# A change to a kernel

A Trainium2 kernel in Tile for eight cores. Each change is traced through the code before it is run; then its result is given, and at the end why.

## The inputs

From the reference program:

~~~python
D_MODEL = 1024
BATCH = 1
SEQ = 512
DEPTH = 2
HEAD_DIM = 64
NA_HEADS = 8
DIFF_HEADS = 4
GQA_Q_HEADS = 8
GQA_KV_HEADS = 2
BRANCH_WIDTH = 512
N_BRANCHES = 3
D_FF = 2816
GRID_W = 64
NA_WIN_ROWS = 8
NA_WIN_COLS = 16
WINDOW = 128
BLOCK = 128
T5_BUCKETS = 32
T5_MAX_DIST = 128
T5_HEADS = DIFF_HEADS + GQA_Q_HEADS
NEG_INF = -1e30
EPS = 1e-6
PROJ_SPLITS = (
    NA_HEADS * HEAD_DIM, NA_HEADS * HEAD_DIM, NA_HEADS * HEAD_DIM,
    DIFF_HEADS * 2 * HEAD_DIM, DIFF_HEADS * 2 * HEAD_DIM, DIFF_HEADS * 2 * HEAD_DIM,
    GQA_Q_HEADS * HEAD_DIM, GQA_KV_HEADS * HEAD_DIM, GQA_KV_HEADS * HEAD_DIM,
)
W_IN_COLS = sum(PROJ_SPLITS)
PROJ_OFFSETS = tuple(sum(PROJ_SPLITS[:i + 1]) for i in range(len(PROJ_SPLITS) - 1))
kernel_name = "hybrid_parallel_gated_encoder"
_drawn_inputs = setup_float32
def setup_float32(seed: int = 0) -> dict:
    key = jax.random.key(0)
    ks = jax.random.split(key, 16)
    def nrm(k, shape, scale):
        return jax.random.normal(k, shape, jnp.float32) * scale
    return {
        "x": nrm(ks[0], (BATCH, SEQ, D_MODEL), 1.0),
        "w_in": nrm(ks[1], (DEPTH, D_MODEL, W_IN_COLS), D_MODEL ** -0.5),
        "w_branch": nrm(ks[2], (DEPTH, N_BRANCHES, BRANCH_WIDTH, D_MODEL), BRANCH_WIDTH ** -0.5),
        "w_gate": nrm(ks[3], (DEPTH, D_MODEL, N_BRANCHES * D_MODEL), D_MODEL ** -0.5),
        "b_gate": nrm(ks[4], (DEPTH, N_BRANCHES * D_MODEL), 0.02),
        "w_o": nrm(ks[5], (DEPTH, D_MODEL, D_MODEL), D_MODEL ** -0.5),
        "norm_g": 1.0 + nrm(ks[6], (DEPTH, 3, D_MODEL), 0.02),
        "final_g": 1.0 + nrm(ks[7], (D_MODEL,), 0.02),
        "ffn_w_gate": nrm(ks[8], (DEPTH, 2, D_MODEL, D_FF), D_MODEL ** -0.5),
        "ffn_w_up": nrm(ks[9], (DEPTH, 2, D_MODEL, D_FF), D_MODEL ** -0.5),
        "ffn_w_down": nrm(ks[10], (DEPTH, 2, D_FF, D_MODEL), D_FF ** -0.5),
        "na_rpb": nrm(ks[11], (DEPTH, NA_HEADS, 2 * NA_WIN_ROWS - 1, 2 * NA_WIN_COLS - 1), 0.1),
        "diff_lambda": nrm(ks[12], (DEPTH, 4, HEAD_DIM), 0.1),
        "diff_subln_g": 1.0 + nrm(ks[13], (DEPTH, 2 * HEAD_DIM), 0.02),
        "gqa_sink": nrm(ks[14], (DEPTH, GQA_Q_HEADS), 0.5),
        "rel_bias_table": nrm(ks[15], (T5_BUCKETS, T5_HEADS), 0.1),
    }
def setup_float32(seed=0):
    import zlib
    import numpy as np
    out = dict(_drawn_inputs(seed))
    spreads = {}
    factors = {'b_gate': 8.0,
     'final_g': 2.855,
     'na_rpb': 6.242,
     'diff_lambda': 2.699,
     'diff_subln_g': 4.578,
     'gqa_sink': 8.0}
    for name, (base, spread) in spreads.items():
        noise = np.random.default_rng([zlib.crc32(name.encode()), seed]).standard_normal(out[name].shape)
        drawn = base * np.exp(spread * noise) if base else spread * noise
        out[name] = __import__('jax').numpy.asarray(drawn.astype(out[name].dtype))
    for name, factor in factors.items():
        out[name] = (out[name] * factor).astype(out[name].dtype)
    return out
def setup_inputs():
    return {k: jnp.asarray(v).astype(jnp.bfloat16) for k, v in setup_float32(0).items()}
~~~

## The kernel

This version passes the check below. Parts that the changes do not touch are left out, as marked.

~~~python
import math
import ml_dtypes
import numpy as np
from concourse import bass, mybir
BF = mybir.dt.bfloat16
F32 = mybir.dt.float32
ALU = mybir.AluOpType
ACT = mybir.ActivationFunctionType
GROUPS = [list(range(8))]
# ... lines 10 to 17 stand in the diff
    return {
        "final_g": (a,),
        "ffn_w_gate": (None, None, None, a),
        "ffn_w_up": (None, None, None, a),
        "ffn_w_down": (None, None, a, None),
        "w_branch": (None, None, None, a),
# ... lines 24 to 47 left out
def kernel(tc, ins, outs):
    nc = tc.nc
    v, sc, gp, te, sy = nc.vector, nc.scalar, nc.gpsimd, nc.tensor, nc.sync
# ... lines 51 to 59 left out
    with (
        tc.sbuf_pool(name="wts", bufs=1) as wp,
        tc.sbuf_pool(name="keep", bufs=1) as kp,
        tc.sbuf_pool(name="work", bufs=2) as sp,
        tc.psum_pool(name="ps", bufs=8) as pp,
        tc.manual_schedule(engines={ET.PE, ET.DVE, ET.Activation, ET.SP}),
    ):
        def psum(dtype=F32, n=512):
            return pp.tile([128, n], dtype, tag="ps", name="ps")
        def bc_cols(ap, n):
# ... lines 70 to 78 stand in the diff
        grow = kp.tile([8, 128], BF, name="grow")
        sc.dma_start(out=grow[:], in_=ins["norm_g"][0, 0].rearrange("(k p) -> k p", p=128))
        onehot = kp.tile([33, 1024], BF, name="onehot")
        sc.dma_start(out=onehot[:], in_=d_onehot[:, :])
        namask = kp.tile([128, 64], BF, name="namask")
        sc.dma_start(out=namask[:], in_=d_namask[:, :])
        queue = []
        def wdma(out, in_):
            i = sy.dma_start(out=out, in_=in_)
            if len(queue) >= FREE:
                tc.add_manual_dep(
                    i.ins,
                    queue[-DEPTH].ins.name,
                    mybir.DependencyInfo(mybir.DependencyClass.Sync, mybir.DependencyReason.DATA),
# ... lines 93 to 120 stand in the diff
        par = kp.tile([128, 2], F32, name="par")
        sy.dma_start(out=par[:], in_=d_par[bass.ds(pid, 1), :].broadcast_to([128, 2]))
        tabs = kp.tile([33, 2], BF, name="tabs")
        v.memset(tabs[32:33, 0:1], 0.0)
        v.memset(tabs[32:33, 1:2], 1.0)
        sy.dma_start(out=tabs[0:32, 0:1], in_=ins["rel_bias_table"][:, bass.ds(pid // 2, 1)])
        sy.dma_start(out=tabs[0:32, 1:2], in_=ins["rel_bias_table"][:, bass.ds(pid + 4, 1)])
        lamw = kp.tile([128, 2, 4, 64], BF, name="lamw")
        sy.dma_start(
            out=lamw[:],
            in_=ins["diff_lambda"][:, :, :].rearrange("l a d -> (l a d)").unsqueeze(0)
            .broadcast_to([128, 512]).rearrange("p (l a d) -> p l a d", l=2, a=4),
        )
        subg = kp.tile([128, 2], BF, name="subg")
        sy.dma_start(out=subg[:], in_=ins["diff_subln_g"][:, :].rearrange("l p -> p l"))
        bgr = kp.tile([128, 2, 3], BF, name="bgr")
        for l in range(2):
            sy.dma_start(
                out=bgr[:, l, :],
                in_=ins["b_gate"][l].rearrange("(b f) -> f b", b=3)[bass.ds(pid * 128, 128), :],
            )
        sinkr = kp.tile([128, 2], BF, name="sinkr")
        sy.dma_start(out=sinkr[:], in_=ins["gqa_sink"][:, :].rearrange("l o -> o l").broadcast_to([128, 2]))
        win, wgt, wac, wbb, wo = {}, {}, {}, {}, {}
        def load_attn(l, part):
            if part == 0:
                win[l] = wp.tile([128, 8, 768], BF, tag="win", name=f"win{l}")
            w, src = win[l], ins["w_in"][l]
            def col(c0, off, n):
                for k in range(0, 8, 512 // n):
                    wdma(
                        w[:, k : k + 512 // n, c0 : c0 + n],
                        src[k * 128 : (k + 512 // n) * 128, bass.ds(off, n)].rearrange("(k p) m -> p k m", p=128),
                    )
            h, kvh = pid // 2, pid // 4
            if part == 0:
                col(256, h * 128 + 1536, 128)
                col(384, h * 128 + 2048, 128)
                col(0, pid * 64, 64)
                col(64, pid * 64 + 3072, 64)
            else:
                col(128, pid * 64 + 512, 64)
                col(192, kvh * 64 + 3584, 64)
                col(512, pid * 64 + 1024, 64)
                col(576, h * 128 + 2560, 128)
                col(704, kvh * 64 + 3712, 64)
        def load_gate(l):
            g = wp.tile([128, 8, 3, 128], BF, tag="wgt", name=f"wgt{l}")
            for b in range(3):
                for k in range(0, 8, 4):
                    wdma(
                        g[:, k : k + 4, b, :],
                        ins["w_gate"][l][k * 128 : k * 128 + 512, bass.ds(pid * 128 + b * 1024, 128)].rearrange(
# ... lines 174 to 177 left out
        def load_out(l):
            a = wp.tile([128, 8, 128], BF, name=f"wac{l}")
            wdma(a[0:64], ins["w_branch"][l, 0].rearrange("(r p) m -> p r m", p=64))
            wdma(a[64:128], ins["w_branch"][l, 2].rearrange("(r p) m -> p r m", p=64))
            b_ = wp.tile([128, 4, 128], BF, name=f"wbb{l}")
            wdma(b_[:], ins["w_branch"][l, 1].rearrange("(r p) m -> p r m", p=128))
            o = wp.tile([128, 8, 128], BF, name=f"wo{l}")
            for k in range(0, 8, 4):
                wdma(
                    o[:, k : k + 4, :],
                    ins["w_o"][l][k * 128 : k * 128 + 512, :].rearrange("(r p) m -> p r m", p=128),
                )
# ... lines 190 to 199 stand in the diff
        xgo = {}
# ... lines 201 to 206 stand in the diff
            v.tensor_scalar(hg32[:], g32[:], 0.5, None, ALU.mult)
            pt = psum(BF, 1024)
            for b in range(4):
                te.transpose(pt[:, b * 128 : (b + 1) * 128], xin[:, b, :], ident[:])
            for s in range(2):
                sc.copy(xres[s][:], pt[:, s * HT : (s + 1) * HT])
                next_xg(s, 1)
        def next_xg(s, gi):
            t = sp.tile([128, HT], F32, tag=f"xgo{s}", bufs=1, name="xgo")
            v.tensor_scalar(t[:], xres[s][:], g32[:, gi : gi + 1], None, ALU.mult)
            xgo[s] = t
        gk = kp.tile([128, 8], F32, name="gk")
        def first_g():
            ps = psum(BF, 1024)
            te.transpose(ps[:, 0:8], grow[:], ident[0:8, 0:8])
            v.tensor_copy(gk[:], ps[:, 0:8])
        def first(s):
            o = Half()
            def turn_x():
                o.bank = [psum(BF, 1024) for _ in range(2)]
                for k in range(8):
                    for b in range(2):
                        c0 = (k % 4) * HT + b * 128
                        te.transpose(
                            o.bank[k // 4][:, c0 : c0 + 128], xa[s][:, b, k * 128 : (k + 1) * 128], ident[:]
                        )
            def scale_x():
# ... lines 234 to 240 stand in the diff
            def norm_x():
                ss = sp.tile([128, 2], F32, tag=f"rct{s}", bufs=1, name="ss")
                for b in range(2):
                    junk = sp.tile([128, 1024], BF, tag=f"yac{s}", bufs=1, name="junk")
                    sc.activation(junk[:], xa[s][:, b, :], ACT.Square, scale=1.0 / 32, accum_out=ss[:, b : b + 1])
                t = sp.tile([128, 2], F32, tag=f"rcu{s}", bufs=1, name="rcu")
                gp.tensor_scalar(t[:], ss[:], EPS, None, ALU.add)
                o.rc = sp.tile([128, 2], F32, tag=f"rc{s}", name="rc")
                gp.tensor_tensor(o.rc[:], t[:], mhalf[:, 0:2], ALU.pow)
            o.pre, o.red, o.upd, o.ssq = lambda: None, turn_x, scale_x, norm_x
            return o
        def bcasts(stream, items):
            with tc.collective(
                replica_groups=GROUPS, shared_outs=[d for d, *_ in items], sems=len(items), stream=stream
            ) as cc:
                incs = []
                for sem, (d, s_, mode, pat) in zip(cc.sems, items):
                    incs.append(cc.remote_dma_broadcast_einops(d, s_, remote_sem=sem, **{mode: pat}))
                for sem, inc, (d, *_) in zip(cc.sems, incs, items):
                    cc.wait_inc(sem, inc, acquire=[d])
# ... lines 261 to 273 stand in the diff
            o.sq = sp.tile([128, HT], BF, tag=f"sq{s}", bufs=1, name="sq")
            sc.activation(o.sq[:], xres[s][:], ACT.Square)
            if gi < 6:
                next_xg(s, gi + 1)
        def send_q(s, o):
            ps = psum()
            te.matmul(ps[0:1, 0:HT], lhsT=ones[:, 0:1], rhs=o.sq[:], start=True, stop=True)
            row = sp.tile([1, HT], BF, tag=f"row{s}", bufs=1, name="row")
            sc.copy(row[:], ps[0:1, 0:HT])
            o.sg = sp.tile([8, HT], BF, tag=f"sg{s}", bufs=1, name="sg")
            bcasts(f"q{s}", [(o.sg[:], row[:], "repeat", "R p f -> S (R p) f")])
        def rcol(s, o):
            if hasattr(o, "rc"):
                return o.rc
            sg = o.sg
            ps = psum()
            for b in range(2):
                te.matmul(
                    ps[:, b : b + 1], lhsT=sg[:, b * 128 : (b + 1) * 128], rhs=inv[0:8, 0:1], start=True, stop=True
                )
            t = sp.tile([128, 2], F32, tag=f"rct{s}", bufs=1, name="rct")
            v.tensor_scalar(t[:], ps[:, 0:2], EPS, None, ALU.add)
            r = sp.tile([128, 2], F32, tag=f"rc{s}", name="rc")
            gp.tensor_tensor(r[:], t[:], mhalf[:, 0:2], ALU.pow)
            return r
        def rdiag(s, rc):
            dg = sp.tile([128, HT], BF, tag=f"rdg{s}", bufs=1, name="rdg")
            for b in range(2):
                v.tensor_scalar(dg[:, b * 128 : (b + 1) * 128], ident[:], rc[:, b : b + 1], None, ALU.mult)
            return dg
        def rbc(s, dg):
            ps = psum()
            te.matmul(ps[:, 0:HT], lhsT=ones[:], rhs=dg[:], start=True, stop=True)
# ... lines 307 to 378 stand in the diff
                        for j in js:
                            te.matmul(
# ... lines 381 to 390 stand in the diff
                if q == 3:
                    v.tensor_copy(dst[:, 0:HT], db[q][:, 0:HT])
                    sc.copy(dst[:, HT:512], db[q][:, HT:512])
                elif q == 1:
                    v.tensor_copy(dst, db[q][:])
                else:
                    sc.copy(dst, db[q][:])
# ... lines 398 to 403 stand in the diff
                if got is None:
                    return
                o.t4 = sp.tile([128, 4, HT], BF, tag=f"yac{s}", bufs=1, name="t4")
                v.tensor_tensor(o.t4[:], got[:, 0:4, :], got[:, 4:8, :], ALU.add)
            def red():
                if got is None:
                    o.ps = mm()
                    return
                o.ps = psum()
                for r_ in range(4):
                    te.matmul(o.ps[:, 0:HT], lhsT=ident[:], rhs=o.t4[:, r_, :], start=r_ == 0, stop=r_ == 3)
            def upd():
                add_term(s, gi, o, o.ps[:, 0:HT])
            def ssq():
                send_q(s, o)
            o.pre, o.red, o.upd, o.ssq = pre, red, upd, ssq
            return o
        nab, bdt, bgt, neglam, subs, hb, nsink, ebs, nraw = {}, None, None, {}, {}, {}, {}, {}, {}
        t5w = None
        def t5_vectors():
            for which, scr in ((0, scr_d), (1, scr_g)):
                vec = sp.tile([128, 1024], BF, tag=f"md{which}", bufs=1, name="vec")
                tb = tabs[:, which : which + 1].broadcast_to([33, 128])
                for hf in range(2):
                    ps = psum()
                    te.matmul(ps[:], lhsT=tb, rhs=onehot[:, hf * 512 : (hf + 1) * 512], start=True, stop=True)
                    sc.activation(vec[:, hf * 512 : (hf + 1) * 512], ps[:], ACT.Copy, scale=8.0)
                sy.dma_start(out=scr[0 : 128 * 1024].rearrange("(p j) -> p j", j=1024), in_=vec[:])
        def t5_load():
            nonlocal t5w, bgt
            t5w = sp.tile([128, 896], BF, tag="vt", bufs=1, name="bdw")
            sy.dma_start(
                out=t5w[:], in_=scr_d[127 : 127 + 128 * 1023].rearrange("(p j) -> p j", j=1023)[:, 0:896]
            )
            bgt = kp.tile([128, 384], BF, name="bgt")
            sy.dma_start(
                out=bgt[:], in_=scr_g[383 : 383 + 128 * 1023].rearrange("(p j) -> p j", j=1023)[:, 0:384]
            )
        def t5_end():
            nonlocal bdt
            bdt = kp.tile([128, 768], BF, name="bdt")
            v.tensor_scalar(bdt[:], t5w[:, 128:896], par[:, 0:1], None, ALU.mult)
            v.scalar_tensor_tensor(bdt[:], t5w[:, 0:768], par[:, 1:2], bdt[:], ALU.mult, ALU.add)
        def na_store(l):
            sy.dma_start(
                out=scr_n[l][:].rearrange("(r j) -> r j", j=465),
                in_=ins["na_rpb"][l, 0].rearrange("a b -> (a b)").unsqueeze(0).broadcast_to([REP, 465]),
            )
        def na_load(l):
            raw = sp.tile([128, 528], BF, tag=f"yb{l}", bufs=1, name="nraw")
            for up in range(2):
                base = 480 - 31 * up
                sy.dma_start(
                    out=raw[64 * up : 64 * up + 64, 0:498],
# ... lines 458 to 460 left out
        def na_end(l):
            nb = kp.tile([128, 15, 64], BF, name=f"nb{l}")
            for c0 in (0, 31, 62):
                n = min(31, 64 - c0)
                win_ = nraw[l][:, c0 : c0 + 465].rearrange("p (a b) -> p a b", b=31)[:, :, 0:n]
                v.scalar_tensor_tensor(
                    nb[:, :, c0 : c0 + n], win_, 8.0, bc_cols(namask[:, c0 : c0 + n], 15), ALU.mult, ALU.add
                )
            nab[l] = nb
            pr = kp.tile([128, 2, 64], F32, tag="lampr", name="lampr")
            v.tensor_tensor(pr[:], lamw[:, l, 0:4:2, :], lamw[:, l, 1:4:2, :], ALU.mult)
            sm = kp.tile([128, 2], F32, tag="lamsm", name="lamsm")
            v.tensor_reduce(sm[:], pr[:], mybir.AxisListType.X, ALU.add)
            ex = kp.tile([128, 2], F32, tag="lamex", name="lamex")
            sc.activation(ex[:], sm[:], ACT.Exp)
            nl = kp.tile([128, 1], F32, name=f"neglam{l}")
            lam_init = 0.8 - 0.6 * math.exp(-0.3 * l)
            v.scalar_tensor_tensor(nl[:], ex[:, 1:2], -lam_init, ex[:, 0:1], ALU.add, ALU.subtract)
            neglam[l] = nl
            sg_ = kp.tile([128, 1], F32, name=f"subs{l}")
            v.tensor_scalar(sg_[:], subg[:, l : l + 1], 1.0 - lam_init, None, ALU.mult)
            subs[l] = sg_
            h_ = kp.tile([128, 3], F32, name=f"hb{l}")
            v.tensor_scalar(h_[:], bgr[:, l, :], 0.5, None, ALU.mult)
            hb[l] = h_
            ns = kp.tile([128, 1], F32, name=f"nsink{l}")
            v.tensor_scalar(ns[:], sinkr[:, l : l + 1], -1.0, None, ALU.mult)
            nsink[l] = ns
        sx_g = [kp.tile([128, 400], F32, name=f"sxg{t}") for t in range(4)]
        def score_tile(name):
            return sp.tile([128, 512], F32, tag="sx", bufs=4, name=name)
        def ttr(ps, bias, init, out_s):
# ... lines 493 to 511 left out
        def turn(p, dg, nb_, tag, eng=None):
            pt = psum()
# ... lines 514 to 521 left out
            pb = sp.tile([128, 512], BF, tag="pt" + tag, bufs=3, name="pt")
            (eng or sc.copy)(pb[:, 0 : nb_ * 128], pt[:, 0 : nb_ * 128])
            return pb
        def attention(l, inp, pend, next_gi):
# ... lines 526 to 531 left out
            def proj_bank(s, c0):
                bank = psum()
# ... lines 534 to 584 left out
            def gate(s, b):
                ps = psum()
# ... lines 587 to 591 left out
            def gate_out(s, b):
                gr = sp.tile([128, HT], F32, tag="gr", bufs=3, name="gr")
# ... lines 594 to 615 left out
            def turn_diff(e0, g0, e1_, g1):
                pt = psum()
# ... lines 618 to 629 left out
            def pv_diff(ab):
                po = psum()
                for kt in range(4):
                    te.matmul(
# ... lines 634 to 639 left out
                sq = sp.tile([128, 128], BF, tag="dsq", name="dsq")
                ss = sp.tile([128, 1], F32, tag="dss", name="dss")
                sc.activation(sq[:], po[:, 0:128], ACT.Square, scale=128.0**-0.5, accum_out=ss[:])
                t1 = sp.tile([128, 1], F32, tag="dt1", name="dt1")
                gp.tensor_scalar(t1[:], ss[:], EPS, None, ALU.add)
                rd = sp.tile([128, 1], F32, tag="drd", name="drd")
                gp.tensor_tensor(rd[:], t1[:], mhalf[:, 0:1], ALU.pow)
# ... lines 647 to 651 left out
            def sub_dd(po):
                dd = sp.tile([128, 128], BF, tag="ddg", name="ddg")
                v.tensor_scalar(dd[:], ident[:], po[1][:], None, ALU.mult)
                return dd
            def sub_send(s, ob, dd):
                pq = psum()
                te.matmul(pq[:, 0:128], lhsT=ob[:], rhs=dd[:], start=True, stop=True)
                dmsg = sp.tile([128, 128], BF, tag=f"dmsg{s}", bufs=1, name="dmsg")
                sc.activation(dmsg[:], pq[:, 0:128], ACT.Copy, scale=subs[l][:])
                yb = sp.tile([128, 8, 128], BF, tag=f"yb{s}", bufs=1, name="yb")
                bcasts(f"d{s}", [(yb[:], dmsg[:], "repeat", "R p f -> S p R f")])
                return yb
            def pv(py, half, b, pb, k0, nb_):
                r0, c0 = (0, 0) if half == 0 else (64, 192)
                for kt in range(nb_):
                    te.matmul(
                        py[r0 : r0 + 64, b * 128 : (b + 1) * 128],
                        lhsT=vt[:, k0 + kt, c0 : c0 + 64],
# ... lines 670 to 673 left out
            def y_send(s, py):
                ymsg = sp.tile([128, HT], BF, tag=f"ymsg{s}", bufs=1, name="ymsg")
                sc.copy(ymsg[:], py[:, 0:HT])
                yac = sp.tile([128, 8, HT], BF, tag=f"yac{s}", bufs=1, name="yac")
                bcasts(f"y{s}", [(yac[:], ymsg[:], "repeat", "R p f -> S p R f")])
                return yac
            def branches(s, yac, yb):
                pa, pc, pb_ = psum(), psum(), psum()
                for r_ in range(8):
                    te.matmul(
                        pa[:, 0:HT], lhsT=wac[l][0:64, r_, :], rhs=yac[0:64, r_, :], start=r_ == 0, stop=r_ == 7
                    )
                    te.matmul(
                        pc[:, 0:HT], lhsT=wac[l][64:128, r_, :], rhs=yac[64:128, r_, :], start=r_ == 0, stop=r_ == 7
                    )
                for h in range(4):
                    te.matmul(
# ... lines 691 to 697 left out
                for b, ps in ((0, pa), (2, pc), (1, pb_)):
                    m_ = sp.tile([128, HT], F32, tag=f"m{b}", name="m")
                    v.scalar_tensor_tensor(m_[:], tg[s, b][:], 1.0, ps[:, 0:HT], ALU.add, ALU.mult)
                    ms.append(m_)
                    if b == 2:
                        v.tensor_tensor(ms[0][:], ms[0][:], ms[1][:], ALU.add)
                mm = sp.tile([128, HT], BF, tag=f"mm{s}", bufs=1, name="mm")
                v.tensor_tensor(mm[:], ms[0][:], ms[2][:], ALU.add)
                md = sp.tile([128, 8, HT], BF, tag=f"md{s}", bufs=1, name="md")
                bcasts(f"m{s}", [(md[:], mm[:], "repeat", "R p f -> S p R f")])
                return md
            def out_mm(md):
                ps = psum()
                for r_ in range(8):
                    te.matmul(ps[:, 0:HT], lhsT=wo[l][:, r_, :], rhs=md[:, r_, :], start=r_ == 0, stop=r_ == 7)
                return ps
            proj(0, pend)
            if pend:
                pend.red()
            keep_kd(0)
            if pend:
                pend.upd()
            values(0)
            keep_qd(0)
            keep_kac(0)
            keep_qa(0)
# ... lines 724 to 733 stand in the diff
            e1, e2, e3, e4 = psum(), psum(), psum(), psum()
            s_diff(e1[:, 0:256], 0, 0, 0, 256)
            s_diff(e2[:, 0:256], 0, 1, 0, 256)
            s_na(e1[:, 256:512], 0, 0, 256)
            s_gqa(e2[:, 256:512], 0, 0, 256)
            s_na(e3[:, 0:256], 1, 0, 256)
            s_gqa(e4[:, 0:256], 1, 0, 256)
            xd = [score_tile("sxd") for _ in range(2)]
            xn = [score_tile("sxn") for _ in range(2)]
            nd0 = ttr(e1[:, 0:256], b_diff(0, 0, 256), BIG, xd[0][:, 0:256])
            nd1 = ttr(e2[:, 0:256], b_diff(0, 0, 256), BIG, xd[1][:, 0:256])
            nn0 = ttr(e1[:, 256:512], b_na(0, 0, 256), BIG, xn[0][:, 0:256])
            ng0 = ttr(e2[:, 256:512], b_gqa(0, 0, 256), nsink[l][:], sx_g[0][:, 0:256])
            nn1 = ttr(e3[:, 0:256], b_na(1, 0, 256), BIG, xn[1][:, 0:256])
            ng1 = ttr(e4[:, 0:256], b_gqa(1, 0, 256), nsink[l][:], sx_g[1][:, 0:256])
            eg0 = expo(sx_g[0], 257, ng0, "g")
            gate(0, 1)
            gate_out(0, 0)
            gate_out(0, 1)
            gg0 = diag(eg0[1])
            proj(1)
            keep_kd(1)
            keep_kac(1)
            values(1, (0,))
            l1, l2, l3 = psum(), psum(), psum()
            s_diff(l1[:, 0:256], 0, 0, 256, 512)
            s_diff(l2[:, 0:256], 0, 1, 256, 512)
            s_na(l1[:, 256:512], 0, 256, 512)
            s_gqa(l2[:, 256:384], 1, 256, 384)
# ... lines 763 to 772 left out
            ps_d = [psum(), psum()]
# ... lines 774 to 785 left out
            xd = [score_tile("sxd") for _ in range(2)]
            nd0 = ttr(ps_d[0][:], b_diff(1, 0, 512), BIG, xd[0][:])
            ps_n, ps_g = [None, None], [None, None]
            ps_n[0] = psum()
# ... lines 790 to 801 left out
            py = psum()
# ... lines 803 to 808 left out
            xn = [score_tile("sxn") for _ in range(2)]
            nn0 = ttr(ps_n[0][:], b_na(2, 0, 512), BIG, xn[0][:])
            en0 = expo(xn[0], 512, nn0, "n")
            ps_n[1], ps_g[0], ps_g[1] = psum(), psum(), psum()
# ... lines 813 to 839 left out
            py = psum()
# ... lines 841 to 849 left out
            gate_out(1, 2)
            warm_table(ACT.Silu)
            t0 = tail(0, next_gi, lambda: out_mm(md0))
            t0.red()
            t0.upd()
            md1 = branches(1, yac1, yb1)
# ... lines 856 to 888 stand in the diff
        for l in range(2):
            if l == 0:
                load_ffn(1, 0)
                load_out(1)
            cur = attention(l, cur, cur[1], 3 * l + 2)
            if l == 0:
# ... lines 895 to 917 stand in the diff
~~~

## The check

Each version is built for the chip and then run in the instruction-level simulator with its race detector on. The run must end, and the outputs must be finite and agree with the reference within bounds. A version can fail by a data race, a semaphore race, a deadlock, NaN or inf, wrong values, a read of memory that it has not written, or a refusal by the build. The simulator fills memory that was never written with NaN and refuses most reads of bytes that still belong to an earlier tile. Tile gives a tile its slot at its first write; tiles of one tag take their slots in the order in which the code first writes them, while other ready work may be reordered; a deadlock over slots is found when the kernel is built.

## Change 1, to the kernel above

~~~diff
--- before.py
+++ after.py
@@ -10,8 +10,8 @@
 EPS = 1e-6
 HT = 256
 NEG = -1e30
-DEPTH = 4
-FREE = 30
+DEPTH = 3
+FREE = 20
 ET = mybir.EngineType
 def input_shard_spec():
     a = ("core_a", "core_b", "hbm")
@@ -70,9 +70,9 @@
             return ap.unsqueeze(1).broadcast_to([ap.shape[0], n, ap.shape[1]])
         xa = [sp.tile([128, 2, 1024], BF, tag=f"got{s}", bufs=1, name="xa") for s in range(2)]
         def load_x(s):
-            sy.dma_start(
-                out=xa[s][:], in_=ins["x"][0, s * HT : (s + 1) * HT, :].rearrange("(b p) f -> p b f", p=128)
-            )
+            for b in range(2):
+                t0 = s * HT + b * 128
+                sy.dma_start(out=xa[s][:, b, :], in_=ins["x"][0, t0 : t0 + 128, :])
         load_x(0)
         ident = kp.tile([128, 128], BF, name="ident")
         sc.dma_start(out=ident[:], in_=d_ident[:, :])
@@ -93,28 +93,29 @@
                     reason="bounded prefetch",
                 )
             queue.append(i)
-        wg, wu, wd = {}, {}, {}
+        wgu, wd = {}, {}
         def load_ffn(l, i):
-            g = wp.tile([128, 8, 352], BF, tag="wg", bufs=2, name=f"wg{l}{i}")
-            u = wp.tile([128, 8, 352], BF, tag="wu", bufs=2, name=f"wu{l}{i}")
+            w = wp.tile([128, 8, 704], BF, tag="wgu", bufs=2, name=f"wgu{l}{i}")
             d = wp.tile([128, 3, 1024], BF, tag="wd", bufs=2, name=f"wd{l}{i}")
             gs = ins["ffn_w_gate"][l, i].rearrange("(k p) m -> p k m", p=128)
             us = ins["ffn_w_up"][l, i].rearrange("(k p) m -> p k m", p=128)
-            for w, ws in ((g, gs), (u, us)):
+            for c0, ws in ((0, gs), (352, us)):
                 for q in range(0, 8, 2):
-                    wdma(w[:, q : q + 2, :], ws[:, q : q + 2, :])
+                    wdma(w[:, q : q + 2, c0 : c0 + 352], ws[:, q : q + 2, :])
             if l == 0 and i == 0:
                 load_x(1)
             for k in range(2):
                 wdma(d[:, k, :], ins["ffn_w_down"][l, i, k * 128 : k * 128 + 128, :])
             wdma(d[0:96, 2, :], ins["ffn_w_down"][l, i, 256:352, :])
-            wg[l, i], wu[l, i], wd[l, i] = g, u, d
+            wgu[l, i], wd[l, i] = w, d
         load_ffn(0, 0)
         pid = sy.partition_id()
         xin = kp.tile([128, 4, 128], BF, name="xin")
         sy.dma_start(
             out=xin[:], in_=ins["x"][0][:, bass.ds(pid * 128, 128)].rearrange("(b p) f -> p b f", p=128)
         )
+        gfr = kp.tile([128, 128], BF, name="gfr")
+        sy.dma_start(out=gfr[:], in_=ins["final_g"][:].unsqueeze(0).broadcast_to([128, 128]))
         graw = kp.tile([7, 128], BF, name="graw")
         sy.dma_start(out=graw[0:6, :], in_=ins["norm_g"][:, :, bass.ds(pid * 128, 128)].rearrange("l i p -> (l i) p"))
         sy.dma_start(out=graw[6:7, :], in_=ins["final_g"][:].unsqueeze(0))
@@ -190,10 +191,20 @@
             wac[l], wbb[l], wo[l] = a, b_, o
         ones = kp.tile([128, 128], BF, name="ones")
         v.memset(ones[:], 1.0)
+        wake = sp.tile([128, 512], BF, tag="ptn", bufs=3, name="wake")
+        v.memset(wake[:], 0.0)
+        ps = psum()
+        for _ in range(8):
+            te.matmul(ps[:], lhsT=ones[:], rhs=wake[:], start=True, stop=True)
         inv = kp.tile([8, 1], BF, name="inv")
         v.memset(inv[:], 1.0 / 1024)
         mhalf = kp.tile([128, 2], F32, name="mhalf")
         v.memset(mhalf[:], -0.5)
+        scrap = kp.tile([128, 1], F32, name="scrap")
+        def warm_table(func):
+            sc.activation(scrap[:], mhalf[:, 0:1], func)
+        warm_table(ACT.Silu)
+        identf = kp.tile([128, 128], F32, name="identf")
         xres = [kp.tile([128, HT], F32, name=f"xres{s}") for s in range(2)]
         g32 = kp.tile([128, 7], F32, name="g32")
         hg32 = kp.tile([128, 7], F32, name="hg32")
@@ -201,6 +212,7 @@
         class Half:
             pass
         def own_x():
+            v.tensor_copy(identf[:], ident[:])
             ps = psum(BF, 1024)
             te.transpose(ps[:, 0:7], graw[:], ident[0:7, 0:7])
             v.tensor_copy(g32[:], ps[:, 0:7])
@@ -234,7 +246,7 @@
                 o.xg = sp.tile([128, 8, HT], BF, tag=f"xg{s}", bufs=1, name="xg")
                 for k in range(8):
                     src = o.bank[k // 4][:, (k % 4) * HT : (k % 4 + 1) * HT]
-                    if k % 2 == 0:
+                    if k in (0, 1, 2, 4, 6):
                         v.tensor_scalar(o.xg[:, k, :], src, gk[:, k : k + 1], None, ALU.mult)
                     else:
                         sc.activation(o.xg[:, k, :], src, ACT.Copy, scale=gk[:, k : k + 1])
@@ -261,13 +273,6 @@
         def add_term(s, gi, o, src):
             msg = sp.tile([128, HT], BF, tag=f"msg{s}", bufs=1, name="msg")
             v.scalar_tensor_tensor(msg[:], src, hg32[:, gi : gi + 1], xgo[s][:], ALU.mult, ALU.add)
-            if gi == 6:
-                pt = psum(BF, 1024)
-                for b in range(2):
-                    te.transpose(pt[:, b * 128 : (b + 1) * 128], msg[:, b * 128 : (b + 1) * 128], ident[:])
-                on = sp.tile([128, HT], BF, tag=f"on{s}", bufs=1, name="on")
-                v.tensor_copy(on[:], pt[:, 0:HT])
-                msg = on
             o.xg = sp.tile([128, 8, HT], BF, tag=f"xg{s}", bufs=1, name="xg")
             bcasts(f"x{s}", [(o.xg[:], msg[:], "repeat", "R p f -> S p R f")])
             v.scalar_tensor_tensor(xres[s][:], src, 0.5, xres[s][:], ALU.mult, ALU.add)
@@ -307,72 +312,98 @@
             r = sp.tile([128, HT], F32, tag=f"r{s}", name="r")
             sc.copy(r[:], ps[:, 0:HT])
             return r
-        scrap = kp.tile([128, 1], F32, name="scrap")
-        def warm_table(func):
-            sc.activation(scrap[:], mhalf[:, 0:1], func)
         MS = (128, 128, 96)
         def reduce_mm(got):
             ps = psum()
             for r_ in range(8):
                 te.matmul(ps[:, 0:HT], lhsT=ident[:], rhs=got[:, r_, :], start=r_ == 0, stop=r_ == 7)
             return ps
-        def ffn_half(s, l, i, inp, pend):
-            g, u, d = wg[l, i], wu[l, i], wd[l, i]
-            banks, gus, sis, acts = [], [], [], []
-            def up(j, es=(0, 1)):
-                m = MS[j]
-                if 0 in es:
-                    banks.append(psum())
-                bank = banks[j]
-                for e in es:
-                    w = (g, u)[e]
-                    for k in range(8):
+        def ffn_half(s, l, i, inp, pend, first_=False, last=False):
+            w, d = wgu[l, i], wd[l, i]
+            banks, gus, sis, acts = {}, {}, {}, {}
+            def up(j, e):
+                if e == 0:
+                    banks[j] = psum()
+                for k in range(8):
+                    te.matmul(
+                        banks[j][:, e * HT : (e + 1) * HT],
+                        lhsT=w[:, k, e * 352 + j * 128 : e * 352 + j * 128 + 128],
+                        rhs=inp.xg[:, k, :],
+                        start=k == 0,
+                        stop=k == 7,
+                    )
+            def up_rest():
+                banks[2] = psum()
+                for k in range(8):
+                    for b in range(2):
                         te.matmul(
-                            bank[0:m, e * HT : (e + 1) * HT],
-                            lhsT=w[:, k, j * 128 : j * 128 + m],
-                            rhs=inp.xg[:, k, :],
-                            start=k == 0,
+                            banks[2][:, b * 192 : (b + 1) * 192].rearrange("p (e m) -> p e m", e=2),
+                            lhsT=inp.xg[:, k, b * 128 : (b + 1) * 128],
+                            rhs=w[:, k, :].rearrange("p (e m) -> p e m", e=2)[:, :, 256:352],
+                            start=k == 0 and b == 0,
                             stop=k == 7,
+                            skip_group_check=True,
                         )
+            def act_rest(rc):
+                si = sp.tile([128, 2, 96], BF, tag=f"sr{s}", bufs=1, name="sr")
+                t = sp.tile([128, 2, 96], BF, tag=f"tr{s}", bufs=1, name="tr")
+                for b in range(2):
+                    c0 = b * 192
+                    sc.activation(si[:, b, :], banks[2][:, c0 : c0 + 96], ACT.Silu, scale=rc[:, b : b + 1])
+                    v.scalar_tensor_tensor(
+                        t[:, b, :], banks[2][:, c0 + 96 : c0 + 192], rc[:, b : b + 1], si[:, b, :], ALU.mult, ALU.mult
+                    )
+                return t
+            def turn_rest(t):
+                pt = psum(BF, 1024)
+                for b in range(2):
+                    te.transpose(pt[0:96, b * 128 : (b + 1) * 128], t[:, b, :], ident[:])
+                a = sp.tile([128, HT], BF, tag=f"act{s}2", bufs=1, name="act")
+                sc.copy(a[0:96], pt[0:96, 0:HT])
+                acts[2] = a
             def gu(j):
-                m = MS[j]
-                t = sp.tile([128, 2, HT], BF, tag=f"gu{s}", bufs=3, name="gu")
-                v.tensor_tensor(
-                    t[0:m], banks[j][0:m, :].rearrange("p (e t) -> p e t", e=2), bc_cols(r[0:m, :], 2), ALU.mult
-                )
-                si = sp.tile([128, HT], BF, tag=f"si{s}", bufs=3, name="si")
-                sc.activation(si[0:m], t[0:m, 0, :], ACT.Silu)
-                gus.append(t)
-                sis.append(si)
+                t = sp.tile([128, 2, HT], BF, tag=f"gu{s}", bufs=2, name="gu")
+                v.tensor_tensor(t[:], banks[j][:].rearrange("p (e t) -> p e t", e=2), bc_cols(r[:], 2), ALU.mult)
+                si = sp.tile([128, HT], BF, tag=f"si{s}", bufs=2, name="si")
+                sc.activation(si[:], t[:, 0, :], ACT.Silu)
+                gus[j], sis[j] = t, si
             def fin(j):
-                m = MS[j]
                 a = sp.tile([128, HT], BF, tag=f"act{s}{j}", bufs=1, name="act")
-                v.tensor_tensor(a[0:m], sis[j][0:m], gus[j][0:m, 1, :], ALU.mult)
-                acts.append(a)
-            up(0, (0,))
-            rc = rcol(s, inp)
-            up(0, (1,))
-            up(1, (0,))
+                v.tensor_tensor(a[:], sis[j][:], gus[j][:, 1, :], ALU.mult)
+                acts[j] = a
+            if first_:
+                up(0, 0)
+                up(0, 1)
+                up_rest()
+                rc = rcol(s, inp)
+            else:
+                up_rest()
+                rc = rcol(s, inp)
+                up(0, 0)
+                up(0, 1)
             dg = rdiag(s, rc)
+            tr = act_rest(rc)
             if pend:
                 pend.pre()
             r = rbc(s, dg)
-            up(1, (1,))
+            up(1, 0)
+            gu(0)
             if pend:
                 pend.red()
-            gu(0)
+            turn_rest(tr)
+            up(1, 1)
             if pend:
                 pend.upd()
-            up(2)
+            fin(0)
             gu(1)
-            fin(0)
-            fin(1)
-            if pend:
-                pend.ssq()
-            gu(2)
-            fin(2)
+            if last:
+                fin(1)
+                if pend:
+                    pend.ssq()
+                return last_down(d, acts)
             db = [psum() for _ in range(4)]
-            for js in ((0, 1), (2,)):
+            first_mm = True
+            for js in ((2, 0), (1,)):
                 for q in range(4):
                     for e in range(2):
                         c0 = (2 * q + e) * 128
@@ -381,10 +412,15 @@
                                 db[q][:, e * HT : (e + 1) * HT],
                                 lhsT=d[0 : MS[j], j, c0 : c0 + 128],
                                 rhs=acts[j][0 : MS[j], :],
-                                start=j == 0 and e == 0,
-                                stop=j == 2,
+                                start=j == 2 and e == 0,
+                                stop=j == 1,
                                 skip_group_check=True,
                             )
+                    if first_mm and q == 1:
+                        first_mm = False
+                        fin(1)
+                        if pend:
+                            pend.ssq()
             part = sp.tile([128, 8, HT], BF, tag=f"part{s}", bufs=1, name="part")
             for q in range(4):
                 dst = part[:, 2 * q : 2 * q + 2, :].rearrange("p e t -> p (e t)")
@@ -398,6 +434,83 @@
             got = sp.tile([128, 8, HT], BF, tag=f"got{s}", bufs=1, name="got")
             bcasts(f"a{s}", [(got[:], part[:], "rearrange", "R p S f -> S p R f")])
             return got
+        def last_down(d, acts):
+            gots = []
+            for b in range(2):
+                db = [psum(), psum()]
+                for j in (2, 0, 1):
+                    for m in range(8):
+                        te.matmul(
+                            db[m // 4][:, (m % 4) * 128 : (m % 4 + 1) * 128],
+                            lhsT=d[0 : MS[j], j, m * 128 : m * 128 + 128],
+                            rhs=acts[j][0 : MS[j], b * 128 : (b + 1) * 128],
+                            start=j == 2 and m % 4 == 0,
+                            stop=j == 1,
+                            skip_group_check=True,
+                        )
+                part = sp.tile([128, 8, 128], BF, tag=f"part{b}", bufs=1, name="partb")
+                sc.copy(part[:, 0:4, :].rearrange("p e t -> p (e t)"), db[0][:])
+                v.tensor_copy(part[:, 4:8, :].rearrange("p e t -> p (e t)"), db[1][:])
+                got = sp.tile([128, 8, 128], BF, tag=f"md{b}", bufs=1, name="gotb")
+                bcasts(f"a{b}", [(got[:], part[:], "rearrange", "R p S f -> S p R f")])
+                gots.append(got)
+            return gots
+        def own_turned():
+            t = sp.tile([128, 4, 128], F32, tag="sx", bufs=4, name="xt")
+            ps = psum()
+            for b in range(4):
+                te.transpose(
+                    ps[:, b * 128 : (b + 1) * 128], xres[b // 2][:, (b % 2) * 128 : (b % 2 + 1) * 128], identf[:]
+                )
+            v.tensor_copy(t[:].rearrange("p b f -> p (b f)"), ps[:])
+            return t
+        def final_tail(xt, blocks, got, ch):
+            o, n = Half(), len(blocks)
+            def red():
+                o.ps = psum()
+                for b in range(n):
+                    for r_ in range(8):
+                        te.matmul(
+                            o.ps[:, b * 128 : (b + 1) * 128],
+                            lhsT=got[:, r_, b * 128 : (b + 1) * 128],
+                            rhs=ident[:],
+                            start=r_ == 0,
+                            stop=r_ == 7,
+                        )
+            def upd():
+                y = sp.tile([128, n, 128], F32, tag="gr", bufs=3, name="y")
+                for b, t in enumerate(blocks):
+                    v.scalar_tensor_tensor(
+                        y[:, b, :], o.ps[:, b * 128 : (b + 1) * 128], 0.5, xt[:, t, :], ALU.mult, ALU.add
+                    )
+                msg = sp.tile([128, n, 128], BF, tag=f"msg{ch}", bufs=1, name="ymsg")
+                v.tensor_tensor(msg[:], y[:], bc_cols(gfr[:], n), ALU.mult)
+                o.out = sp.tile([128, 8, n, 128], BF, tag=f"xg{ch}", bufs=1, name="out")
+                bcasts(f"x{ch}", [(o.out[:].rearrange("p r b f -> p r (b f)"),
+                                   msg[:].rearrange("p b f -> p (b f)"), "repeat", "R p f -> S p R f")])
+                o.ss = sp.tile([128, n], F32, tag=f"rct{ch}", bufs=1, name="ss")
+                for b in range(n):
+                    junk = sp.tile([128, 128], BF, tag="dsq", name="junk")
+                    sc.activation(junk[:], y[:, b, :], ACT.Square, scale=1.0 / 32, accum_out=o.ss[:, b : b + 1])
+            def ssq():
+                o.sg = sp.tile([128, 8, n], F32, tag=f"sgf{ch}", bufs=1, name="sgf")
+                bcasts(f"q{ch}", [(o.sg[:], o.ss[:], "repeat", "R p f -> S p R f")])
+            def store():
+                t = sp.tile([128, n], F32, tag=f"rcu{ch}", bufs=1, name="rf")
+                v.tensor_reduce(t[:], o.sg[:].rearrange("p r b -> p b r"), mybir.AxisListType.X, ALU.add)
+                t2 = sp.tile([128, n], F32, tag=f"rcv{ch}", bufs=1, name="rf2")
+                gp.tensor_scalar(t2[:], t[:], EPS, None, ALU.add)
+                rc = sp.tile([128, n], F32, tag=f"rc{ch}", name="rf3")
+                gp.tensor_tensor(rc[:], t2[:], mhalf[:, 0:n], ALU.pow)
+                for b, tb in enumerate(blocks):
+                    res = sp.tile([128, 8, 128], BF, tag=f"yac{tb % 2}", bufs=1, name="res")
+                    v.tensor_scalar(res[:, 0:4, :], o.out[:, 0:4, b, :], rc[:, b : b + 1], None, ALU.mult)
+                    sc.activation(res[:, 4:8, :], o.out[:, 4:8, b, :], ACT.Copy, scale=rc[:, b : b + 1])
+                    sy.dma_start(
+                        out=outs[0][0, tb * 128 : tb * 128 + 128, :], in_=res[:].rearrange("p r f -> p (r f)")
+                    )
+            o.pre, o.red, o.upd, o.ssq, o.store = lambda: None, red, upd, ssq, store
+            return o
         def tail(s, gi, mm, got=None):
             o = Half()
             def pre():
@@ -724,10 +837,6 @@
             if pend:
                 pend.ssq()
             gate(0, 0)
-            if l == 0:
-                t5_end()
-                na_end(0)
-                na_end(1)
             for t in range(4):
                 n = GK[t][1] - GK[t][0]
                 v.tensor_copy(sx_g[t][:, n : n + 1], nsink[l][:])
@@ -856,33 +965,32 @@
             t0.ssq()
             t1 = tail(1, next_gi, lambda: out_mm(md1))
             return [t0, t1]
-        def ffn(l, i, cur, pend, gi, between=None, pe=False):
-            got = ffn_half(0, l, i, cur[0], pend)
+        def ffn(l, i, cur, pend, gi, between=None):
+            got = ffn_half(0, l, i, cur[0], pend, first_=l == 0 and i == 0)
             ta = tail(0, gi, None, got)
             if between:
                 between()
             got_b = ffn_half(1, l, i, cur[1], ta)
-            if pe:
-                return [ta, tail(1, gi, lambda: reduce_mm(got_b))]
             return [ta, tail(1, gi, None, got_b)]
         def second():
             own_x()
             t5_vectors()
+            na_end(0)
         first_g()
         cur = [first(0), first(1)]
         cur[0].red()
+        cur[0].ssq()
         cur[0].upd()
-        cur[0].ssq()
-        warm_table(ACT.Silu)
         for l in range(2):
             na_store(l)
         load_attn(0, 0)
-        load_attn(0, 1)
         for l in range(2):
             na_load(l)
-        cur = ffn(0, 0, cur, cur[1], 1, second, pe=False)
+        load_attn(0, 1)
+        cur = ffn(0, 0, cur, cur[1], 1, second)
         warm_table(ACT.Exp)
         t5_load()
+        t5_end()
         load_gate(0)
         load_out(0)
         load_ffn(0, 1)
@@ -895,23 +1003,23 @@
                 load_attn(1, 0)
                 load_attn(1, 1)
                 load_gate(1)
-            cur = ffn(l, 1, cur, cur[1], 3 * l + 3, pe=l == 1)
             if l == 0:
+                cur = ffn(l, 1, cur, cur[1], 3)
+                na_end(1)
                 load_ffn(1, 1)
-                cur = ffn(1, 0, cur, cur[1], 4, pe=False)
+                cur = ffn(1, 0, cur, cur[1], 4)
                 warm_table(ACT.Exp)
-        cur[1].pre()
-        cur[1].red()
-        cur[1].upd()
-        cur[1].ssq()
-        for s in range(2):
-            rc = rcol(s, cur[s])
-            for b in range(2):
-                res = sp.tile([128, 8, 128], BF, tag=("yac", "md")[s] + str(b), bufs=1, name="res")
-                src = cur[s].xg[:, :, b * 128 : (b + 1) * 128]
-                if b == 0:
-                    v.tensor_scalar(res[:], src, rc[:, b : b + 1], None, ALU.mult)
-                else:
-                    sc.activation(res[:], src, ACT.Copy, scale=rc[:, b : b + 1])
-                t0 = s * HT + b * 128
-                sy.dma_start(out=outs[0][0, t0 : t0 + 128, :], in_=res[:].rearrange("p r f -> p (r f)"))
+        got = ffn_half(0, 1, 1, cur[0], cur[1])
+        xt = own_turned()
+        fa = final_tail(xt, (0, 1), got, 0)
+        gots = ffn_half(1, 1, 1, cur[1], fa, last=True)
+        fb = [final_tail(xt, (2 + b,), gots[b], 1 - b) for b in range(2)]
+        fb[0].red()
+        fb[0].upd()
+        fb[0].ssq()
+        fa.store()
+        fb[1].red()
+        fb[1].upd()
+        fb[1].ssq()
+        fb[0].store()
+        fb[1].store()
~~~

### Trace

1. The diff, hunk by hunk.
 - `DEPTH`/`FREE`: 4/30 become 3/20, the prefetch bound in `wdma`.
 - `load_x`: two DMAs per half into `xa[s]`, tag `got{s}`.
 - `load_ffn`: one tile `wgu` [128, 8, 704] replaces `wg` and `wu`.
 - `gfr`: a new tile [128, 128] loaded from `final_g`.
 - `wake`: a tile of tag `ptn` and eight matmuls into one bank. `warm_table` moves up; `identf` is new and is filled in `own_x`.
 - `scale_x`: a different DVE/ACT split. `add_term` loses its `gi == 6` branch.
 - `ffn_half`: rewritten with `up_rest`, `act_rest`, `turn_rest`, and a `last` path.
 - New: `last_down`, `own_turned`, `final_tail`, with tags `part`, `md`, `sx`, `gr`, `msg`, `xg`, `sgf`, `rcv`, `yac`.
 - `attention` loses `t5_end()`, `na_end(0)`, `na_end(1)`. `second` gains `na_end(0)`, `t5_end` follows `t5_load`, and `na_end(1)` follows `ffn(0, 1)`.
 - The driver's ending is rewritten, and `cur[0].ssq()` precedes `cur[0].upd()`.

2. `queue[-DEPTH]` names the third latest transfer and is reached only once 20 are queued. The index is valid.

3. `load_x`: t0 = 0, 128, then 256, 384. Each writes `xa[s][:, b, :]`, so both planes are covered before `turn_x` reads them.

4. `wgu`: gate goes to columns 0–351, up to 352–703. `up(1, 1)` reads 480–607 and `up(0, 0)` reads 0–127, both inside the tile. Bytes per partition per buffer: 8·704·2 = 11264, the same as two tiles of 5632. No growth here.

5. `wake` and `ones` are both memset before the matmuls, and the output is 512 fp32, one bank. `warm_table` reads `mhalf` after its memset. `identf` is written in `own_x`, long before `own_turned`.

6. `up_rest`: is the one start flag enough for both b? The trip k=0, b=0 clears the bank's bits and writes columns 0–191. The trip k=0, b=1 has no start and meets clear bits in 192–383, so it overwrites; k=1 to 7 accumulate. The Trainium skill's PSUM page gives this rule: `first_mm` clears the whole bank's bits, and later groups on disjoint columns overwrite. Per b the layout is 96 gate columns, then 96 up columns, as `act_rest` reads them.

7. `turn_rest`: input [128, 96] per b, output `pt[0:96, 128]`, copied to `a[0:96]`. The down projection reads `acts[2][0:96]` with `d[0:96, 2, ...]`. All written.

8. Down order (2, 0), then (1): start at j=2, e=0; e=1 of j=2 overwrites on clear bits; stop at j=1. `fin(1)` sits in the first pass after q=1, before any use of `acts[1]`. A `send_q` bank there is first written after `db[1]` and freed by `sc.copy(row...)`, ahead of the evictions.

9. `last_down` (b=0): banks hold m=0–3 and 4–7, start only at j=2, m%4=0. `got` [128, 8, 128] is summed against `ident` with `got` as lhsT, giving token rows. `xt[:, t, :]` has the same layout. `own_turned` comes after `cur[1].upd` inside `ffn_half(0, 1, 1, ...)`, so both `xres` halves are final.

10. `final_tail` slots: `fb[1]` uses ch 0, whose `xg0` and `sgf0` held `fa`'s tiles. `fa.store()` reads them before `fb[1].red()`. `res` uses `yac0`, `yac1`, `yac0`, `yac1` for tb 0–3, and each earlier tile ends with its own store DMA.

11. `scale_x` gives k=0,1,2,4,6 to DVE and 3,5,7 to ACT, so all eight are covered. `norm_x` reads `xa`, not `xg`, so its earlier call needs nothing from `upd`.

12. The moved `t5_end` follows `t5_load` and precedes `attention(0)`, so `bdt` is written before `b_diff` can use it. `na_end(0)` in `second()` runs after `na_load(0)` and frees `yb0` there.

13. `na_end(1)`: who holds its source, and until when? `na_load(1)` runs near the start: `raw = sp.tile([128, 528], BF, tag=f"yb{l}", bufs=1, name="nraw")`, which for l=1 is tag `yb1`, one slot, first written by `sy.dma_start(out=raw[...])`. Its printed readers are in `na_end(1)`: `win_ = nraw[l][:, c0 : c0 + 465]`, on DVE, three trips.

14. Who else needs `yb1`? `sub_send` makes `yb = sp.tile([128, 8, 128], BF, tag=f"yb{s}", bufs=1, name="yb")`, also in layer 0. `attention` ends with `md1 = branches(1, yac1, yb1)`, so half 1 produces a tile of this tag during `attention(0, ...)`. The call to `sub_send` itself is in lines left out, but `yb1` is its return value.

15. The order by hand for l=0: `na_load(1)` takes the only `yb1` slot; `ffn(0, 0)`; `attention(0)` wants `yb1` for the broadcast; `ffn(0, 1)`; only then `na_end(1)`. Before the change `na_end(1)` stood after `gate(0, 0)` in that same attention, ahead of the half 1 `sub_send`. The removed block was what freed the slot in time.

16. Could the scheduler hoist `na_end(1)`? It reads only early data, so its inputs permit it. But `tc.manual_schedule(engines={ET.PE, ET.DVE, ET.Activation, ET.SP})` keeps DVE in written order. `branches(1, ...)` puts DVE work on banks fed from `yb1` (`v.scalar_tensor_tensor(m_[:], ...)`), and that work stands ahead of `na_end(1)`.
 The cycle is: the `yb1` broadcast waits for `nraw[1]`'s release; the release waits for `na_end(1)` on DVE; `na_end(1)` stands behind DVE work of `branches(1)`; that work waits for the broadcast. `bufs=1` leaves no second slot.

17. Could `nraw[1]` be a copy elsewhere? Lines 458–460 only finish `na_load`, which has one printed tile. The before-version's values match a plain `nraw[l] = raw`. The assignment is unseen, yet the printed shape, 465 columns from c0 up to 62 (527 of 528), fits `raw` exactly.

18. Weighing: the arithmetic of the new FFN split and the final tail closes. The slot cycle on `yb1` is met on every schedule that keeps DVE's order, and it arises when slots are assigned, before any value is computed. The forecast is a deadlock over slots, found at build.

Verdict before the run: it deadlocks (chance of passing: 5 in 100).

### Result

The version deadlocked.

~~~text
concourse.bass_interp.DeadlockException: Deadlock detected!
Tile yb_1251 (needed by I-1253, InstRemoteDMABroadcastHostgenTriggerAnt from kernel.py::265) is waiting for a slot of tag 'yb1' of pool 'work' (bufs=1); all of that tag's slots are held by nraw_240.
Tile wgu11_1714 (needed by I-1716, InstDMACopy from kernel.py::87) is waiting for a slot of tag 'wgu' of pool 'wts' (bufs=2); all of that tag's slots are held by wgu01_630, wgu10_643.
If the tiles on a line above must be live at the same time, raise bufs= for their tag or give some of them another tag.
Core 0, ins I-1255, InstRemoteDMABroadcastHostgenTriggerAnt from kernel.py::270 deadlocked waiting for instruction I-1253, InstRemoteDMABroadcastHostgenTriggerAnt from kernel.py::265 to complete in instruction I-1255
Core 0, ins I-1256, InstRemoteWaitInc from kernel.py::272 deadlocked waiting for instruction I-1255, InstRemoteDMABroadcastHostgenTriggerAnt from kernel.py::270 to complete in instruction I-1256
Core 0, ins I-1256, InstRemoteWaitInc from kernel.py::272 deadlocked waiting for instruction I-1253, InstRemoteDMABroadcastHostgenTriggerAnt from kernel.py::265 to start in instruction I-1256
Core 0, ins I-1308, InstRemoteDMABroadcastHostgenTriggerAnt from kernel.py::265 deadlocked waiting for instruction I-1256, InstRemoteWaitInc from kernel.py::272 to start in instruction I-1308
Core 0, ins I-1310, InstRemoteDMABroadcastHostgenTriggerAnt from kernel.py::270 deadlocked waiting for instruction I-1308, InstRemoteDMABroadcastHostgenTriggerAnt from kernel.py::265 to complete in instruction I-1310
Core 0, ins I-1311, InstRemoteWaitInc from kernel.py::272 deadlocked waiting for instruction I-1310, InstRemoteDMABroadcastHostgenTriggerAnt from kernel.py::270 to complete in instruction I-1311
Core 0, ins I-1311, InstRemoteWaitInc from kernel.py::272 deadlocked waiting for instruction I-1308, InstRemoteDMABroadcastHostgenTriggerAnt from kernel.py::265 to start in instruction I-1311
[cut]
~~~

## Trying a fix

Steps 13 to 16 found this fault: yb_1251 is the half 1 tile of `sub_send`, and nraw_240 is `na_load(1)`'s tile on the one `yb1` slot. The wgu11_1714 line follows from the stalled layer 0. A repair must place `na_end(1)` before `attention(0)`; that needs no more memory.

~~~diff
--- before.py
+++ after.py
@@ -992,4 +992,5 @@
         t5_load()
         t5_end()
+        na_end(1)
         load_gate(0)
         load_out(0)
@@ -1006,5 +1007,4 @@
             if l == 0:
                 cur = ffn(l, 1, cur, cur[1], 3)
-                na_end(1)
                 load_ffn(1, 1)
                 cur = ffn(1, 0, cur, cur[1], 4)
~~~

All printed readers of `nraw[1]` now stand on DVE ahead of `attention(0)`, so `yb1` is free before its broadcast; `na_end(0)` already frees `yb0` in `second()`. The `lampr`, `lamsm` and `lamex` slots are released by the earlier call, and no tile is added. The main risk is a second fault behind the first, in the new final tail or its broadcasts on reused slots, which the stopped run never reached. Chance of passing: 77 in 100.

The patched version passed the check.

The pass confirms that the earlier call frees `yb1` in time, and the check found no second fault in the final tail; the patched version was not run on a chip. The patch cures the fault. It gives up the late place of `na_end(1)`, whose work now precedes attention. "A repair must place `na_end(1)` before `attention(0)`" is too strong: the kernel before the change called it inside that attention, after `gate(0, 0)`, and passed.

## Why change 1 failed

The rule comes from the pool's slots: a slot is not handed on until the tile that holds it has had its last use. The `cc.wait_inc` here itself holds no engine; the readers of its acquired buffer wait, here the matmuls in `branches`, and through them DVE. In the kernel before the change, the call after `gate(0, 0)` stood ahead of `proj(1)` and of `branches(1, yac1, yb1)`, and so gave the protection.

On a chip. The build stops while the instructions are being ordered, so no program exists and nothing reaches a chip.

The trace in hindsight. Right, and by the reported cause. Steps 13 to 16 decided it and hold. Recounted: 8·704·2 = 11264 bytes equals two tiles of 5632; 62 + 465 = 527 of 528 columns; the last column actually used, 62 + 14·31 + 1 = 497, lies inside the 498 loaded. Step 14 rested on the left-out call of `sub_send`, and step 17 on the unseen assignment to `nraw`; the message settles both. Step 16 took DVE's written order from `tc.manual_schedule`, an inference that the deadlock fits. Steps 2 to 12 found no second fault; the patched version keeps the lines they traced, and only the place of `na_end(1)` differs.

To carry over. When a change moves the last use of a tile, find the later tile that needs its slot (with `bufs=1`, the next tile of that tag) and check that the moved use still stands, on its in-order engine, ahead of any work that depends on that later tile.
